# A change to a kernel

A Trainium2 kernel in Tile. Each change is traced through the code before it is run; then its result is given, and at the end why.

## The inputs

From the reference program:

~~~python
D_MODEL = 1024
BATCH = 1
SEQ = 128
DEPTH = 1
DEC_BATCH = 1
DEC_SEQ = 2048
PAST_LEN = 128
GRID_W = 64
N_DN_HEADS = 4
DN_HEAD_K = 128
DN_HEAD_V = 128
QK_WIDTH = N_DN_HEADS * DN_HEAD_K
DN_WIDTH = N_DN_HEADS * DN_HEAD_V
N_FOURIER_GROUPS = 4
FOURIER_GROUP = 128
FOURIER_WIDTH = N_FOURIER_GROUPS * FOURIER_GROUP
MIX_WIDTH = DN_WIDTH + FOURIER_WIDTH
N_DIR = 2
CONV_K = 3
CHUNK = 64
D_FF = -(-8 * D_MODEL // (3 * 256)) * 256
QKV_WIDTH = 2 * QK_WIDTH + DN_WIDTH
IN_SPLITS = [QKV_WIDTH, QKV_WIDTH + DN_WIDTH, QKV_WIDTH + DN_WIDTH + N_DIR * N_DN_HEADS,
             QKV_WIDTH + DN_WIDTH + 2 * N_DIR * N_DN_HEADS]
IN_COLS = QKV_WIDTH + DN_WIDTH + 2 * N_DIR * N_DN_HEADS + FOURIER_WIDTH
RMS_EPS = 1e-6
kernel_name = "hybrid_deltanet_fourier_diffusion_step"
_drawn_inputs = setup_inputs
def setup_inputs(seed: int = 0) -> dict:
    key = jax.random.key(seed)
    ks = jax.random.split(key, 24)
    nrm = lambda k, s, sc: jax.random.normal(k, s, jnp.float32) * sc
    L, D, H = DEPTH, D_MODEL, N_DN_HEADS
    state_shape = (DEC_BATCH, L, H, DN_HEAD_K, DN_HEAD_V)
    dt = jnp.exp(jax.random.uniform(ks[13], (L, N_DIR, H), jnp.float32,
                                    np.log(1e-3), np.log(1e-1)))
    return {
        "x_prompt": nrm(ks[0], (BATCH, SEQ, D), 1.0),
        "x_sample": nrm(ks[1], (DEC_BATCH, DEC_SEQ, D), 1.0),
        "c": nrm(ks[2], (DEC_BATCH, D), 1.0),
        "state_dn_fwd": nrm(ks[3], state_shape, DN_HEAD_K ** -0.5),
        "state_dn_bwd": nrm(ks[4], state_shape, DN_HEAD_K ** -0.5),
        "c_ctx": nrm(ks[5], (D,), 1.0),
        "w_ada": nrm(ks[6], (L, D, 6 * D), D ** -0.5),
        "b_ada": nrm(ks[7], (L, 6 * D), 0.02),
        "g_mix": 1.0 + nrm(ks[8], (L, D), 0.02),
        "w_in": nrm(ks[9], (L, D, IN_COLS), D ** -0.5),
        "w_conv": nrm(ks[10], (L, CONV_K, QKV_WIDTH), CONV_K ** -0.5),
        "a_log": jnp.log(jax.random.uniform(ks[11], (L, N_DIR, H), jnp.float32, 1.0, 16.0)),
        "dt_bias": dt + jnp.log(-jnp.expm1(-dt)),
        "g_o": 1.0 + nrm(ks[12], (L, DN_HEAD_V), 0.02),
        "w_fno": nrm(ks[14], (L, N_FOURIER_GROUPS, FOURIER_GROUP, FOURIER_GROUP), FOURIER_GROUP ** -0.5),
        "w_out": nrm(ks[15], (L, MIX_WIDTH, D), MIX_WIDTH ** -0.5),
        "g_ffn": 1.0 + nrm(ks[16], (L, D), 0.02),
        "w_gu": nrm(ks[17], (L, D, 2 * D_FF), D ** -0.5),
        "w_down": nrm(ks[18], (L, D_FF, D), D_FF ** -0.5),
        "g_final": 1.0 + nrm(ks[19], (D,), 0.02),
    }
def setup_inputs(seed=0):
    import zlib
    import numpy as np
    out = dict(_drawn_inputs(seed))
    spreads = {}
    factors = {'state_dn_fwd': 5.427, 'state_dn_bwd': 5.266, 'g_o': 8.0, 'g_ffn': 4.241, 'g_final': 2.797}
    for name, (base, spread) in spreads.items():
        noise = np.random.default_rng([zlib.crc32(name.encode()), seed]).standard_normal(out[name].shape)
        drawn = base * np.exp(spread * noise) if base else spread * noise
        out[name] = __import__('jax').numpy.asarray(drawn.astype(out[name].dtype))
    for name, factor in factors.items():
        out[name] = (out[name] * factor).astype(out[name].dtype)
    return out
~~~

## The kernel

This version passes the check below. Parts that the changes do not touch are left out, as marked.

~~~python
from collections import deque
from contextlib import ExitStack, contextmanager
from functools import partial
from itertools import chain
import numpy as np
import concourse.bass as bass
import concourse.tile as tile
from concourse import mybir
F32 = mybir.dt.float32
F32R = mybir.dt.float32r
I32 = mybir.dt.int32
AF = mybir.ActivationFunctionType
ALU = mybir.AluOpType
PSUM = bass.MemoryType.PSUM
DRAM = bass.MemoryType.DRAM
P = 128
D = 1024
KT = D // P
NS = 2048
NP = 128
N = NS + NP
NT = N // P
CH = 64
NC = N // CH
H = 4
DFF = 2816
FT = DFF // P
EPS = 1e-6
FW = 528
# ... lines 30 to 35 stand in the diff
    def put(group, name, m):
        CONSTS[name] = (group, sum(x.shape[1] for x in parts[group]), m.shape[1])
        parts[group].append(np.asarray(m, np.float64).astype(np.float32))
    put("all", "ident", np.eye(P))
    put("all", "ones", np.ones((P, P)))
    i = np.arange(P)
    same = (i[:, None] // CH) == (i[None, :] // CH)
    fwd, bwd = same & (i[:, None] <= i[None, :]), same & (i[:, None] >= i[None, :])
    swap = (i + CH) % P
    put("gates", "tri_f", fwd)
    put("gates", "tri_b", bwd)
    put("gates", "tri_fs", fwd[:, swap])
    put("gates", "tri_bs", bwd[:, swap])
    put("gates", "blk", same)
    put("gates", "half0", np.repeat((i < CH)[:, None], P, 1))
    put("gates", "half1", np.repeat((i >= CH)[:, None], P, 1))
    put("gates", "sel0", i[:, None] == (i % CH)[None, :])
    put("gates", "sel1", i[:, None] == CH + (i % CH)[None, :])
    c = np.arange(CH)
    put("all", "mask_f", np.tile(np.where(c[None, :] >= c[:, None], 0.0, -1e30), (2, 1)))
    put("all", "mask_b", np.tile(np.where(c[None, :] <= c[:, None], 0.0, -1e30), (2, 1)))
    a64 = 2 * np.pi * ((c[:, None] * c[None, :]) % CH) / CH
    half = np.concatenate([np.cos(a64[:, :32]), np.cos(a64[:, 32:33]), np.sin(a64[:, 1:32])], 1)
    put("fourier", "col_dft", np.kron(np.eye(2), half).reshape(P, 2, 16, 4).transpose(0, 2, 1, 3).reshape(P, P))
# ... lines 60 to 62 left out
    put("fourier", "row_c", np.kron(np.cos(a32), np.eye(4)) * s)
    put("fourier", "row_ns", -np.kron(np.sin(a32), np.eye(4)) * s)
    put("fourier", "row_32", np.tile(np.concatenate([np.cos(a32), -np.sin(a32)], 1) * s, (4, 1)))
    a128 = 2 * np.pi * ((i[:, None] * i[None, :]) % P) / P
    put("fourier", "dft", np.concatenate([np.cos(a128), np.sin(a128)], 1))
    put("fourier", "ndft_s", -np.sin(a128))
    return {k: np.concatenate(v, 1) for k, v in parts.items()}
CONST_ARRAYS = _consts()
LANE_ID = np.tile(np.eye(CH, dtype=np.float32).reshape(1, 8, 1, 8, CH), (2, 1, 8, 1, 1)).reshape(P, 8, CH)
class K:
    def __init__(self, tc, A):
        self.tc, self.nc, self.A = tc, tc.nc, A
# ... lines 75 to 81 left out
    def run(self, steps):
        for _ in steps:
            pass
    def c(self, name):
        group, at, w = CONSTS[name]
        return self.cst[group][:, at:at + w]
    def load_consts(self, pool, group):
        t = pool.tile([P, CONST_ARRAYS[group].shape[1]], F32, name="const_" + group, bufs=1)
        self.nc.sync.dma_start(t, self.A["const_" + group])
        self.cst[group] = t
    def pool(self, ctx, name, bufs=1, side=None, **kw):
        return ctx.enter_context(self.tc.tile_pool(name=name, bufs=bufs, side=side, reuse_waits="tile", **kw))
    def mm(self, out, lhsT, rhs, start=True, stop=True):
        self.nc.tensor.matmul(out, lhsT=lhsT, rhs=rhs, start=start, stop=stop)
    def tr(self, out, in_):
        self.nc.tensor.transpose(out=out, in_=in_, identity=self.c("ident")[:in_.shape[0], :in_.shape[0]])
    def tt(self, out, a, b, op, eng=None):
        (eng or self.nc.vector).tensor_tensor(out=out, in0=a, in1=b, op=op)
    def ts(self, out, a, s1, op0, s2=None, op1=None, eng=None):
        kw = {} if op1 is None else {"op1": op1}
        (eng or self.nc.vector).tensor_scalar(out=out, in0=a, scalar1=s1, scalar2=s2, op0=op0, **kw)
    def stt(self, out, a, s, b, op0, op1):
        self.nc.vector.scalar_tensor_tensor(out=out, in0=a, scalar=s, in1=b, op0=op0, op1=op1)
    def act(self, out, in_, f=AF.Copy, **kw):
        self.nc.scalar.activation(out=out, in_=in_, func=f, **kw)
    def bank(self, tag):
        return self.ps.tile([P, 512], F32, tag=tag, name=tag, bufs=self.banks[tag])
    def split(self, hi, lo, src, eng=None, copy=None):
        if copy:
            copy.tensor_copy(hi, src)
        else:
            self.act(hi, src)
        self.tt(lo, src, hi.bitcast(F32), ALU.subtract, eng=eng)
# ... lines 115 to 118 left out
        self.tt(out, x, nh.to_broadcast(list(x.shape)), ALU.pow, eng=self.nc.gpsimd)
    def rstd(self, x, junk):
        ss = self.small.tile([P, 1], F32, tag="ss", name="ss", bufs=4)
        self.act(junk, x, AF.Square, accum_out=ss)
        self.ts(ss, ss, 1.0 / D, ALU.mult, EPS, ALU.add, eng=self.nc.gpsimd)
        r = self.small.tile([P, 1], F32, tag="rstd", name="rstd", bufs=4)
        self.rsqrt(r, ss)
        return r
    def build(self):
        tc = self.tc
        with ExitStack() as ctx:
            self.const = self.pool(ctx, "const", side="left")
            self.small = self.pool(ctx, "small", 2, side="left")
            self.dram = ctx.enter_context(tc.tile_pool(name="dram", bufs=1, space=DRAM))
# ... lines 133 to 137 left out
    def psum(self, *banks):
        self.banks = dict(zip(("m", "acc", "tr"), banks))
        with self.tc.tile_pool(name="ps", bufs=2, space=PSUM, reuse_waits="tile") as self.ps:
            yield
    def setup(self):
        nc, A, const = self.nc, self.A, self.const
        self.cst = {}
        cond = const.tile([P, KT, 2], F32, name="cond")
        nc.sync.dma_start(cond, A["condT"])
        cs = const.tile([P, KT, 2], F32, name="cs")
        self.act(cs, cond, AF.Silu)
# ... lines 149 to 151 left out
        self.split(self.cs4[:, :, 0:2], self.cs4[:, :, 2:4], cs)
# ... lines 153 to 157 left out
        nc.sync.dma_start(self.b_ada, A["b_adaT"])
        self.gains = const.tile([P, 2, KT], F32, name="gains")
        nc.sync.dma_start(self.gains, A["gainsT"])
        self.mod_cols = const.tile([P, 2, 2, KT, 2], F32, name="mod_cols")
        self.g_o = const.tile([P, 1], F32, name="g_o")
        nc.sync.dma_start(self.g_o, A["g_o"])
        self.wconv = const.tile([P, 12, 3], F32, name="wconv")
        nc.sync.dma_start(self.wconv, A["w_convT"])
        d = self.dram.tile
        self.hT = d([2, P, KT, N], F32, name="hT")
        self.f_d = d([N, 512], F32, name="f_d")
        self.z_d = d([2, N, 2, P], F32, name="z_d")
        self.pk_d = d([NC, P, 1024], F32, name="pk_d")
        self.a_d = d([NC, 2, P, P], F32, name="a_d")
        self.l_d = d([2, 4, 4, 2, 2, 2, CH, CH], F32, name="l_d")
        self.t_d = d([2, 2, 4, 4, 2, 2, CH, CH], F32, name="t_d")
        self.lp_d = d([2, 2, 2, 2, CH, CH], F32, name="lp_d")
        self.tp_d = d([2, 2, 2, 2, CH, CH], F32, name="tp_d")
        self.rows_d = d([2, 2, NC, 2, CH], F32, name="rows_d")
        self.srow_d = d([2, 2, 64, P], F32, name="srow_d")
# ... lines 178 to 184 stand in the diff
        v = self.small.tile([P, KT, 4], F32, tag="modv", name="modv", bufs=1)
        for a in range(0, D, 512):
            ps = self.bank(bank)
            col = part * D + a
            for k in range(KT):
                hi, lo, raw = next(tiles)
                w = raw.shape[1]
                if k % w == 0:
                    src = A["w_ada"][k * P:(k + w) * P, col:col + 512]
                    nc.sync.dma_start(raw, src.rearrange("(k p) c -> p k c", p=P))
                self.split(hi, lo, raw[:, k % w], *engs)
                self.mm(ps[:4], self.cs4[:, k], hi, start=(k == 0), stop=False)
                self.mm(ps[:4], self.cs2[:, k], lo, start=False, stop=(k == KT - 1))
                yield
            row = self.stage.tile([4, 512], F32, tag="st", name="row")
            self.act(row, ps[:4])
            pt = self.bank("tr")
            for n in range(4):
                self.tr(pt[:, n * 4:n * 4 + 4], row[:, n * P:(n + 1) * P])
            self.act(v[:, a // P:a // P + 4].rearrange("p k r -> p (k r)"), pt[:, :16])
        bias = self.b_ada[:, part * KT:(part + 1) * KT].unsqueeze(2).to_broadcast([P, KT, 2])
        self.tt(v[:, :, 0:2], v[:, :, 0:2], v[:, :, 2:4], ALU.add)
        return v[:, :, 0:2], bias
    def ada_tiles(self):
        while True:
            raw = self.stage.tile([P, 2, 512], F32, tag="st", name="w_raw")
            for _ in range(2):
                w = self.stage.tile([P, 2, 512], F32R, tag="ada", name="w_ada", bufs=2)
                yield w[:, 0], w[:, 1], raw
    def mod_columns(self, which, *source):
        a, b = self.mod_cols[:, which, 0], self.mod_cols[:, which, 1]
        for part, out in ((0, b), (1, a)):
            v, bias = yield from self.mod_part(which * 3 + part, *source)
            self.tt(out, v, bias, ALU.add)
        self.ts(a, a, 1.0, ALU.add)
        self.tt(a, a, self.gains[:, which].unsqueeze(2).to_broadcast([P, KT, 2]), ALU.mult)
    def load_split(self, hi, lo, src, width, raw_p, tag, *engs):
        raw = raw_p.tile([P, width], F32, tag=tag, name="w_raw")
# ... lines 223 to 229 stand in the diff
            sl = slice(g * 512, (g + 1) * 512)
            self.act(xn[:, sl], x[:, sl], AF.Copy, scale=rstd)
        return xn, h
    def norm_T(self, xn, h, which, r, hi, lo):
        for g in range(2):
            ps = self.bank("tr")
            for j in range(4):
                k = g * 4 + j
                self.tr(ps[:, j * P:(j + 1) * P], xn[:, k * P:(k + 1) * P])
            for j in range(4):
                k = g * 4 + j
                a, b = (self.mod_cols[:, which, i, k, r:r + 1] for i in range(2))
                if j < 2:
# ... lines 243 to 250 stand in the diff
            with self.psum(3, 3, 2):
                self.phase_ab()
            with self.psum(4, 2, 2):
                self.scan1()
                self.scan2()
    def phase_ab(self):
        nc, A = self.nc, self.A
        with ExitStack() as left:
            self.stage = self.pool(left, "stage", 3, side="left")
            self.wp = self.pool(left, "w_in", side="left")
            wk = self.w_half(1)
            self.hb = self.pool(left, "hb", 16, side="left")
            wq, ahead = self.phase_a(wk)
            self.gates()
            inv = self.inv = self.pool(self.inv_ctx, "inv", side="right")
            self.sets = [inv.tile([P, 2, 2, 4, 4, 2], F32, name=f"set{i}") for i in range(2)]
            self.setp = inv.tile([P, 2, 2, 2, 2], F32, name="setp")
            with ExitStack() as right:
                ahead = self.qk_pass(self.pool(right, "work_b", 2, side="right"), wq, wk, ahead)
            wv, wz = self.w_half(1), self.w_half(0)
            self.run(self.load_halves(wv, D, nc.gpsimd))
            self.run(self.load_halves(wz, D + 512))
            with ExitStack() as right:
                self.v_pass(self.pool(right, "work_v", 2, side="right"), wv, wz, ahead)
    def w_half(self, half):
        return [[self.wp.tile([P, 512], F32R, tag=f"w{half}{i}{k}", name="w_in") for k in range(KT)] for i in "hl"]
    def load_halves(self, w, col, *engs):
        for k in range(0, KT, 2):
            raw = self.stage.tile([P, 2, 512], F32, tag="st", name="w_raw")
            src = self.A["w_in"][k * P:(k + 2) * P, col:col + 512]
            self.nc.sync.dma_start(raw, src.rearrange("(k p) c -> p k c", p=P))
            for i in range(2):
                self.split(w[0][k + i], w[1][k + i], raw[:, i], *engs)
            yield
    def phase_a(self, wk):
        nc, A = self.nc, self.A
        self.ab = self.stage.tile([P, NT, 16], F32, name="ab", bufs=1)
        with ExitStack() as ctx:
            wp = self.pool(ctx, "wf", side="right")
            work = self.pool(ctx, "work_a", 2, side="right")
            def tiles():
                while True:
                    for hi, lo in zip(*self.w_half(0)):
                        yield hi, lo, self.hb.tile([P, 1, 512], F32, tag="hb", name="w_raw")
            qk = self.load_halves(wk, 512)
            for i, _ in enumerate(self.mod_columns(0, tiles(), "m")):
# ... lines 297 to 299 left out
            wh = [wp.tile([P, FW], F32R, name=f"wfh{k}") for k in range(KT)]
            wl = [wp.tile([P, FW], F32R, name=f"wfl{k}") for k in range(KT)]
            for k in range(KT):
                self.load_split(wh[k], wl[k], A["w_in"][k * P:(k + 1) * P, 2048:2048 + FW], FW, self.stage, "st")
# ... lines 304 to 306 left out
            for n, t in enumerate([16] + list(range(16))):
                rows = slice(t * P, (t + 1) * P)
                x = work.tile([P, D], F32, tag="x", name="x")
                nc.sync.dma_start(x, A["x"][rows])
                hi = work.tile([P, KT, P], F32R, tag="hi", name="hi")
                lo = work.tile([P, KT, P], F32R, tag="lo", name="lo")
                self.norm_T(*self.norm(x, 0, work), 0, int(t == 16), hi, lo)
                nc.scalar.dma_start(self.hT[0, :, :, rows], hi.bitcast(F32))
                nc.gpsimd.dma_start(self.hT[1, :, :, rows], lo.bitcast(F32))
                f = work.tile([P, 512], F32, tag="f", name="f")
                for a, b in ((0, 264), (264, FW)):
                    ps = self.bank("acc")
                    for k in range(KT):
                        self.mm(ps[:, :b - a], hi[:, k], wh[k][:, a:b], start=(k == 0), stop=False)
                        self.mm(ps[:, :b - a], hi[:, k], wl[k][:, a:b], start=False, stop=False)
                        self.mm(ps[:, :b - a], lo[:, k], wh[k][:, a:b], start=False, stop=(k == KT - 1))
# ... lines 323 to 326 left out
                nc.gpsimd.dma_start(self.f_d[rows], f)
# ... lines 328 to 332 left out
    def gates(self):
        nc, A, const = self.nc, self.A, self.const
        W = [P, 2, 2, NC]
        self.beta = self.stage.tile(W, F32, name="beta", bufs=1)
        self.g = self.stage.tile(W, F32, name="g", bufs=1)
# ... lines 338 to 340 left out
        self.gl = const.tile([P, 2, 2, 2, NC], F32, name="gl")
        self.nsr = const.tile(W, F32, name="nsr")
        self.qs = const.tile([P, 2, NC], F32, name="qs")
        with ExitStack() as ctx:
            wk = self.pool(ctx, "work_g", side="right")
            self.load_consts(wk, "gates")
            t4 = lambda name: wk.tile([P, 4, NC], F32, name=name)
            gsc = wk.tile([P, 4, 2, NT, 2], F32, name="gsc")
            dtb = wk.tile([P, 4], F32, name="dtb")
            ea = wk.tile([P, 4], F32, name="ea")
            for h in range(2):
                hs = slice(h * CH, (h + 1) * CH)
                for dst, src in ((dtb, "dt_bias"), (ea, "a_log")):
                    nc.sync.dma_start(dst[hs], A[src].rearrange("(q h) -> h q", h=2)[h].partition_broadcast(CH))
            for c in range(2):
                ps = self.bank("m")
                self.mm(ps[:, :NT * 16], self.c(f"sel{c}"), self.ab.rearrange("p t x -> p (t x)"))
                v = ps[:, :NT * 16].rearrange("x (t q p h) -> x q p t h", q=4, p=2, h=2)
                for h in range(2):
                    hs = slice(h * CH, (h + 1) * CH)
# ... lines 361 to 365 left out
            self.tt(a, a, bc4(dtb), ALU.add)
            ab = wk.tile([P, 2, 4, NC], F32, name="ab_abs")
# ... lines 368 to 372 left out
            self.ts(y, t, 2.0, ALU.add)
            nc.vector.reciprocal(out=y, in_=y)
            self.tt(y, y, t, ALU.mult)
            self.tt(y2, y, y, ALU.mult)
            self.ts(pl, y2, 1.0 / 17, ALU.mult)
            for k in (15, 13, 11, 9, 7, 5, 3):
                self.stt(pl, pl, 1.0 / k, y2, ALU.add, ALU.mult)
            self.stt(pl, pl, 1.0, y, ALU.add, ALU.mult)
            self.ts(a, a, 0.0, ALU.max)
            self.stt(pl, pl, 2.0, a, ALU.mult, ALU.add)
            self.ts(ea, ea, -1.0, ALU.mult)
            self.tt(la, pl, bc4(ea), ALU.mult)
            self.ts(y, b, 0.0, ALU.is_ge)
            self.tt(y, y, tb, ALU.max)
            self.ts(y2, tb, 1.0, ALU.add)
            nc.vector.reciprocal(out=y2, in_=y2)
            self.tt(self.beta.rearrange("p d q c -> p (d q) c"), y, y2, ALU.mult)
            half, full = 2 * NC, 4 * NC
            lall = la.rearrange("p q c -> p (q c)")
            ps, ps2 = self.bank("m"), self.bank("m")
            for d, n in enumerate("fb"):
                lad = lall[:, d * half:(d + 1) * half]
                self.mm(ps[:, d * half:(d + 1) * half], self.c(f"tri_{n}"), lad)
                self.mm(ps[:, full + d * half:full + (d + 1) * half], self.c(f"tri_{n}s"), lad)
            self.mm(ps[:, 2 * full:3 * full], self.c("blk"), lall)
            for h in range(2):
                self.mm(ps2[:, h * full:(h + 1) * full], self.c(f"half{h}"), lall)
# ... lines 400 to 402 left out
            pt = self.bank("tr")
            gr = wk.tile([half, 2, P], F32, name="gr")
            for d in range(2):
                self.tr(pt[:half, d * P:(d + 1) * P], g[:, d * half:(d + 1) * half])
# ... lines 407 to 413 left out
            dl = wk.tile([P, full], F32, name="dl")
# ... lines 415 to 425 left out
        tiles = []
# ... lines 427 to 440 left out
    def project(self, tiles, width, w, col):
        ps = self.bank("acc")
        o = ps[:, :width]
        for k in range(KT):
            hi, lo = tiles[k][0][:, :width], tiles[k][1][:, :width]
            wh, wl = (x[k][:, col:col + P] for x in w)
# ... lines 447 to 450 left out
    def conv_silu(self, pool, ps, segs, n, silu):
        w = self.wconv
        width = segs[-1][0] + segs[-1][1] + segs[-1][3]
        raw = pool.tile([P, BW + NP], F32, tag="conv", name="conv_in")
        ys = [pool.tile([P, BLK], F32, tag="y", name="y", bufs=3) for _ in segs]
        for (off, m, _, _), y in zip(segs, ys):
            self.act(y[:, :m], ps[:, off:off + m], AF.Copy, scale=w[:, n, 1:2])
        self.act(raw[:, :width], ps[:, :width])
        for (off, m, left, right), y, out in zip(segs, ys, silu()):
# ... lines 460 to 464 left out
    def qk_pass(self, work, wq, wk, ahead):
        nc, sets, setp = self.nc, self.sets, self.setp
        late = deque()
        for n, b in enumerate(ORDER):
# ... lines 469 to 475 left out
            def outs(q, slot):
                kqs[q].extend(work.tile([P, 4, 4, CH], F32, tag="kq", name="kq", bufs=3)
# ... lines 478 to 482 left out
            left = [4, 4]
# ... lines 484 to 529 left out
    def pair_products(self, work, n, c0, m, kq, dT, q, ssk):
# ... lines 531 to 535 left out
        ps = self.bank("m")
        for c in range(m):
            lo, hi = ps[0:CH, c * P:(c + 1) * P], ps[CH:P, c * P:(c + 1) * P]
# ... lines 539 to 557 left out
        one = self.c("ones")[:, 0:1]
# ... lines 559 to 563 left out
    def scales(self, work, c0, m, st, ssk):
# ... lines 565 to 572 left out
        for d in range(2):
            s0, s1 = (st[:, i, d].rearrange("p c q -> p q c") for i in range(2))
# ... lines 575 to 579 left out
        ps = self.bank("m")
        self.tr(ps[:m, :P], cols)
        r = pool.tile([P, P], F32, tag="rows", name="rows")
# ... lines 583 to 595 left out
    def invert(self, s):
        nc, pool, st = self.nc, self.inv, self.sets[s]
# ... lines 598 to 600 left out
        raw = pool.tile([P, CH, CH], F32, tag="inv_a", name="inv_a")
# ... lines 602 to 606 left out
        tmp = pool.tile([P, 1024], F32, tag="inv_m", name="inv_m")
# ... lines 608 to 625 left out
    def invert_prompt(self):
        nc, A, pool, st = self.nc, self.A, self.inv, self.setp
        self.rows_of(pool, st.rearrange("p s d c q -> p (s d c q)"), self.sprow_d.rearrange("s u x -> (s u) x"))
        rows = self.sprow_d.rearrange("s (d u) (h i) -> s d (u h) i", d=2, h=2)
        sc = pool.tile([P, 2, CH], F32, tag="inv_s", name="inv_s")
        tb = pool.tile([P, 8], F32, tag="inv_tb", name="inv_tb")
        raw = pool.tile([P, CH, CH], F32, tag="inv_a", name="inv_a")
        tp = self.tp_d.rearrange("d c q h j i -> d (c q h) j i")
# ... lines 634 to 643 left out
        tmp = pool.tile([P, 1024], F32, tag="inv_m", name="inv_m")
# ... lines 645 to 664 left out
    def v_pass(self, work, wv, wz, ahead):
        nc, A = self.nc, self.A
        late = deque()
        for n in [7] + list(range(7)):
# ... lines 669 to 673 left out
            if n == 0:
                groups.append((32, 2, work.tile([P, 2, H, CH], F32, tag="vtp", name="vtp", bufs=1)))
# ... lines 676 to 686 left out
            for t, off in toks:
                ps = self.bank("acc")
                for k in range(KT):
                    hi, lo = (x[:, off:off + P] for x in tiles[k])
                    wh, wl = wz[0][k], wz[1][k]
# ... lines 692 to 724 left out
    def scan1(self):
        nc, A, ctx = self.nc, self.A, self.c_ctx
# ... lines 727 to 741 left out
        for d in range(2):
            for h in range(H):
                st = self.states[d, h] = sp.tile([P, P], F32, tag=f"S{d}{h}", name="S")
                nc.gpsimd.memset(st, 0.0)
        self.steps([(s, 32 + s, 33 - s) for s in range(2)], (0.9, 0.9, 0.9))
        for d in range(2):
            for h in range(H):
                nc.sync.dma_start(A["s_out"][d, h], self.states[d, h])
                st = self.states[d, h] = sp.tile([P, P], F32, tag=f"S{d}{h}", name="S")
# ... lines 751 to 759 left out
        self.wk = self.pool(self.c_ctx, "work_c", 2, side="right")
# ... lines 761 to 776 left out
    def chunk_step(self, d, c, slot):
# ... lines 778 to 783 left out
        src = self.t_d[n // 4, d, n % 4, c0 % 4:c0 % 4 + 2] if c < 32 else self.tp_d[d]
# ... lines 785 to 797 left out
        lo, hi = slice(0, CH), slice(CH, P)
        def pair(q):
            s0, s1 = self.states[d, 2 * q], self.states[d, 2 * q + 1]
# ... lines 801 to 809 left out
            part = o[:, q] if first else sp.tile([P, P], F32, tag=f"o{d}{q}", name="o_part")
# ... lines 811 to 822 left out
            for h2, (st, src) in enumerate(((s0, b0), (s1, b1))):
                new = sp.tile([P, P], F32, tag=f"S{d}{2 * q + h2}", name="S")
                self.stt(new, st, self.gl[:, h2, d, q, c:c + 1], src, ALU.mult, ALU.add)
                self.states[d, 2 * q + h2] = new
            self.tt(o[:, q], o[:, q], bo, ALU.add)
            if not first:
                self.tt(o[:, q], o[:, q], part, ALU.add, eng=nc.gpsimd)
        return [pair(q) for q in range(2)]
    def mod_gate(self, which, tiles, *source):
        v, bias = yield from self.mod_part(3 * which + 2, tiles, *source)
        gate = self.small.tile([P, 2, KT], F32, tag="gate", name="gate", bufs=1)
        self.tt(gate.rearrange("p r k -> p k r"), v, bias, ALU.add)
        pt = self.bank("tr")
        self.tr(pt[:2 * KT, :P], gate.rearrange("p r k -> p (r k)"))
        rows = self.stage.tile([2 * KT, P], F32, tag="st", name="gate_rows")
        self.act(rows, pt[:2 * KT, :P])
        self.nc.scalar.dma_start(self.gate_d[which].rearrange("r (k p) -> (r k) p", p=P), rows)
    def fourier(self, g, fc, sums):
        nc, A = self.nc, self.A
        gs = slice(g * P, (g + 1) * P)
        w = fc.tile([P, P], F32, tag="w", name="w_fno")
        nc.sync.dma_start(w, A["w_fno"][g])
        f = fc.tile([P, NT, P], F32, tag="f", name="f_g")
        nc.sync.dma_start(f, self.f_d[:, gs].rearrange("(t p) d -> p t d", p=P))
# ... lines 847 to 849 left out
        mixf = fp.tile([P, N], F32, tag="mixf", name="mixf")
        pw = self.bank("acc")
# ... lines 852 to 859 left out
        pp = self.bank("acc")
# ... lines 861 to 865 left out
        for t in range(0, 16, 4):
            pc = self.bank("acc")
# ... lines 868 to 871 left out
        po = self.bank("acc")
# ... lines 873 to 877 left out
        for h in range(2):
            xy = [self.bank(sums) for _ in range(2)]
            old = []
            for n in range(9):
# ... lines 882 to 885 left out
                if n < 8:
                    j, odd = 4 * h + n // 2, n % 2
                    uv = self.channels(fp, rc[:, 8 * odd + j], minus if odd else plus)
                    at = (3 - n // 2) * P
                    old.append((xy[odd][:, at:at + P], uv[:, 0:P], uv[:, P:]))
# ... lines 891 to 894 left out
            for n in range(4):
                j, a = 4 * h + n, int(h == n == 0)
                self.tt(grid[:, :, 4 * j + a:4 * j + 4], x[:, 3 - n, :, a:], y[:, 3 - n, :, a:], ALU.add)
            for k in range(4):
                m, at = 4 - int(h == k == 0), 52 - 16 * h - k
                self.tt(grid[:, :, at:at + 4 * m - 3:4], x[:, :m, :, k].rearrange("p s r -> p r s"),
                        y[:, :m, :, k].rearrange("p s r -> p r s"), ALU.subtract)
# ... lines 902 to 907 left out
        ps = self.bank("tr")
# ... lines 909 to 912 left out
    def fouriers(self):
        self.load_consts(self.fp, "fourier")
        for g in range(4):
            yield from self.fourier(g, self.fp, "acc")
    def channels(self, fp, cols, w):
        m = cols.shape[1]
        pu = self.bank("tr")
        self.mm(pu[:m, 0:256], cols, w)
        uv = fp.tile([P, 256], F32, tag="uv", name="uv", bufs=2)
        self.act(uv[:m], pu[:m, 0:256])
        return uv
    def load_wout(self, wo, raw):
        nc, A = self.nc, self.A
        self.woh = [wo.tile([P, D], F32R, name=f"woh{k}") for k in range(KT)]
        self.wol = [wo.tile([P, D], F32R, name=f"wol{k}") for k in range(KT)]
        for k in range(KT):
            w = raw.tile([P, D], F32, tag="wst", name="w_raw")
            nc.sync.dma_start(w, A["w_out"][k * P:(k + 1) * P])
            if k < H:
                self.act(self.woh[k], w, AF.Copy, scale=self.g_o)
                self.stt(self.wol[k], w, self.g_o, self.woh[k].bitcast(F32), ALU.mult, ALU.subtract)
            else:
                self.split(self.woh[k], self.wol[k], w)
        self.g1 = lambda r: self.gate1(wo, r)
    def gate1(self, wo, r):
        g = wo.tile([P, D], F32, tag="g1", name="g1")
        (self.nc.sync if r else self.nc.gpsimd).dma_start(g, self.gate_d[0, r].partition_broadcast(P))
        return g
    def outputs(self):
        g1, tail, ahead = self.g1(1), None, None
        while True:
# ... lines 944 to 946 left out
            if t is None:
                break
            if ahead is None:
# ... lines 950 to 955 left out
            tmp = self.wk.tile([P, D], F32, tag="sq", name="gx")
            for i in range(2):
                sl = slice(i * 512, (i + 1) * 512)
                ps = self.bank("acc")
                for k in range(KT):
                    j = (k + H) % KT
                    self.mm(ps, mh[:, j], self.woh[j][:, sl], start=(k == 0), stop=False)
                    self.mm(ps, mh[:, j], self.wol[j][:, sl], start=False, stop=False)
                    self.mm(ps, ml[:, j], self.woh[j][:, sl], start=False, stop=(k == KT - 1))
                    yield 0.64
                    if i == 0 and k == 6 and tail:
                        tail()
                        tail = None
                        yield 1.7
                    if i == 1 and k == 0 and self.ready and self.ready[0] is not None:
                        ahead = self.mixed(self.ready[0])
                    if i == 1 and k == 5 and ahead:
                        ahead = ahead()
                        yield 0.9
                self.tt(tmp[:, sl], ps, g1[:, sl], ALU.mult)
                self.tt(x[:, sl], x[:, sl], tmp[:, sl], ALU.add)
            if t == 16:
                g1 = self.g1(0)
            rows = slice(t * P, (t + 1) * P)
            self.nc.scalar.dma_start(self.x1_d[rows], x)
# ... lines 981 to 993 stand in the diff
        mh = wk.tile([P, KT, P], F32R, tag="mh", name="mh")
        ml = wk.tile([P, KT, P], F32R, tag="ml", name="ml")
        mf = wk.tile([P, 4, P], F32, tag="mf", name="mf", bufs=1)
        nc.sync.dma_start(mf, self.mixf_d[:, :, rows].rearrange("g p t -> p g t"))
        self.split(mh[:, 4:], ml[:, 4:], mf)
        x = wk.tile([P, D], F32, tag="x", name="x_c")
        nc.sync.dma_start(x, A["x"][rows])
        os = []
        for c2 in range(2):
            c = 2 * t + c2
            o = self.o_tiles.pop(c)
            z = wk.tile([P, 2, P], F32, tag="z", name="z_s")
            nc.sync.dma_start(z, self.z_d[:, c * CH:(c + 1) * CH].rearrange("h i q v -> h i (q v)"))
            ss = self.small.tile([P, 2], F32, tag="sso", name="sso")
            junk = wk.tile([P, P], F32, tag="junk", name="junk", bufs=1)
            for q in range(2):
                self.act(junk, o[:, q], AF.Square, accum_out=ss[:, q:q + 1])
            self.stt(ss, ss, 1.0 / P, self.e2[:, :, c], ALU.mult, ALU.add)
            rw = self.small.tile([P, 2], F32, tag="rwo", name="rwo")
            self.rsqrt(rw, ss)
            for q in range(2):
                self.stt(o[:, q], o[:, q], rw[:, q:q + 1], z[:, q], ALU.mult, ALU.mult)
            os.append(o)
        def make():
            pt = self.bank("tr")
            for c2, o in enumerate(os):
                for q in range(2):
                    self.tr(pt[:, q * 256 + c2 * P:q * 256 + (c2 + 1) * P], o[:, q])
            pv = pt.rearrange("p (q c h i) -> p q h c i", q=2, c=2, h=2)
            dh = mh[:, 0:4].rearrange("p (q h) (c i) -> p q h c i", h=2, c=2)
            dl = ml[:, 0:4].rearrange("p (q h) (c i) -> p q h c i", h=2, c=2)
            for h in range(2):
                self.act(dh[:, :, 1 - h], pv[:, :, h])
# ... lines 1027 to 1122 stand in the diff
                        self.act(tmp, x, AF.Square, accum_out=ss[:, half, n:n + 1])
                        if half == 0:
                            self.tt(x, x, gf[:, cols], ALU.mult)
                            nc.gpsimd.dma_start(self.x1_d[rows, cols], x)
                            continue
                        rstd = self.small.tile([P, 1], F32, tag="rstd", name="rstd", bufs=4)
                        self.tt(rstd, ss[:, 0, n:n + 1], ss[:, 1, n:n + 1], ALU.add, eng=nc.gpsimd)
                        self.ts(rstd, rstd, 1.0 / D, ALU.mult, EPS, ALU.add, eng=nc.gpsimd)
                        self.rsqrt(rstd, rstd)
                        self.act(xs[0], xs[0], AF.Copy, scale=rstd)
                        self.stt(x, x, rstd, gf[:, cols], ALU.mult, ALU.mult)
                        eng = nc.sync if last else nc.gpsimd
                        for h in range(2):
                            eng.dma_start(A["y"][rows, h * 512:(h + 1) * 512], xs[h])
    def down(self, ps, n, ah, al, wh, wl, k):
        ts = slice(n * P, (n + 1) * P)
        self.mm(ps, ah[:, ts], wh, start=(k == 0), stop=False)
        self.mm(ps, ah[:, ts], wl, start=False, stop=False)
        self.mm(ps, al[:, ts], wh, start=False, stop=(k == FT - 1))
OUTS = {"y": (N, D), "s_out": (2, H, P, P)}
def host_arrays(i):
    f = lambda a: np.ascontiguousarray(a)
    a = {k: np.asarray(v) for k, v in i.items()}
    return {
# ... lines 1147 to 1149 left out
        "b_adaT": f(a["b_ada"][0].reshape(48, P).T),
# ... lines 1151 to 1158 left out
        "g_final": f(a["g_final"]),
        "w_gu": f(a["w_gu"][0]),
# ... lines 1161 to 1165 left out
def kernel(**inputs):
# ... lines 1167 to 1170 left out
    A = {k: nc.dram_tensor(k, v.shape, mybir.dt.from_np(v.dtype), kind="ExternalInput").ap() for k, v in arrays.items()}
    A |= {k: nc.dram_tensor(k, s, F32, kind="ExternalOutput").ap() for k, s in OUTS.items()}
    with tile.TileContext(nc, schedule_with_timeline_sim=True) as tc:
        K(tc, A).build()
# ... lines 1175 to 1177 left out
~~~

## The check

Each version is built for the chip and then run in the instruction-level simulator with its race detector on. The run must end, and the outputs must be finite and agree with the reference within bounds. A version can fail by a data race, a semaphore race, a deadlock, NaN or inf, wrong values, a read of memory that it has not written, or a refusal by the build. The simulator fills memory that was never written with NaN and refuses most reads of bytes that still belong to an earlier tile. Tile gives a tile its slot at its first write; tiles of one tag take their slots in the order in which the code first writes them, while other ready work may be reordered; a deadlock over slots is found when the kernel is built.

## Change 1, to the kernel above

~~~diff
--- before.py
+++ after.py
@@ -30,6 +30,10 @@
 BLK = 256
 BW = BLK + 2
 ORDER = [0, 7, 1, 6, 2, 5, 3, 4]
+BLOCKS = [[16, 8, 7, 9, 6, 10], [5, 11, 4, 12, 3, 13], [2, 14, 1, 15, 0]]
+FFN_AT = {t: n * P for n, t in enumerate(sum(BLOCKS, []))}
+M = 6 * P
+HM = M // 2
 CONSTS = {}
 def _consts():
     parts = {"all": [], "gates": [], "fourier": []}
@@ -178,7 +182,7 @@
         self.sprow_d = d([2, 8, P], F32, name="sprow_d")
         self.mixf_d = d([4, P, N], F32, name="mixf_d")
         self.x1_d = d([N, D], F32, name="x1_d")
-        self.h2_d = d([2, P, KT, N], F32, name="h2_d")
+        self.h2_d = d([P, KT, N], F32, name="h2_d")
         self.gate_d = d([2, 2, D], F32, name="gate_d")
     def mod_part(self, part, tiles, bank, *engs):
         nc, A = self.nc, self.A
@@ -223,7 +227,7 @@
         self.nc.sync.dma_start(raw, src)
         self.split(hi[:, :width], lo[:, :width], raw, *engs)
     def norm(self, x, which, work):
-        h = work.tile([P, KT, P], F32, tag="h", name="h", bufs=2 - which)
+        h = work.tile([P, KT, P], F32, tag="h", name="h")
         rstd = self.rstd(x, h.rearrange("p k t -> p (k t)"))
         xn = work.tile([P, D], F32, tag="sq", name="xn")
         for g in range(2):
@@ -243,8 +247,9 @@
                     self.ts(h[:, k], ps[:, j * P:(j + 1) * P], a, ALU.mult, b, ALU.add)
                 else:
                     self.act(h[:, k], ps[:, j * P:(j + 1) * P], AF.Identity, scale=a, bias=b)
-            ks = slice(g * 4, g * 4 + 4)
-            self.split(hi[:, ks], lo[:, ks], h[:, ks])
+            if hi is not None:
+                ks = slice(g * 4, g * 4 + 4)
+                self.split(hi[:, ks], lo[:, ks], h[:, ks])
     def phase_c(self):
         with ExitStack() as self.c_ctx:
             self.inv_ctx = self.c_ctx.enter_context(ExitStack())
@@ -981,13 +986,9 @@
             tail = partial(self.out_norm, t, *self.norm(x, 1, self.wk))
         tail()
     def out_norm(self, t, xn, h):
-        nc, wk = self.nc, self.wk
-        rows = slice(t * P, (t + 1) * P)
-        h2h = wk.tile([P, KT, P], F32R, tag="h2h", name="h2h", bufs=1)
-        h2l = wk.tile([P, KT, P], F32R, tag="h2l", name="h2l", bufs=1)
-        self.norm_T(xn, h, 1, int(t == 16), h2h, h2l)
-        nc.scalar.dma_start(self.h2_d[0, :, :, rows], h2h.bitcast(F32))
-        nc.gpsimd.dma_start(self.h2_d[1, :, :, rows], h2l.bitcast(F32))
+        self.norm_T(xn, h, 1, int(t == 16), None, None)
+        at = FFN_AT[t]
+        self.nc.scalar.dma_start(self.h2_d[:, :, at:at + P], h)
     def mixed(self, t):
         nc, A, wk = self.nc, self.A, self.wk
         rows = slice(t * P, (t + 1) * P)
@@ -1027,96 +1028,156 @@
                 self.tt(dl[:, :, 1 - h], pv[:, :, h], dh[:, :, 1 - h].bitcast(F32), ALU.subtract)
             return mh, ml, x
         return make
+    def ffn_inputs(self, off, sub):
+        nc = self.nc
+        names = ("h11", "T2", "T3", "T1", "h21", "h22", "T4")
+        out = {n: [self.hp.tile([P, 4, HM], F32R, tag=n + x, name="h2") for x in "hl"] for n in names}
+        for c in range(4):
+            r = []
+            for k in (c, c + 4):
+                t = self.st.tile([P, D], F32, tag="st", name="h2_raw")
+                nc.sync.dma_start(t[:, :2 * sub], self.h2_d[:, k, off:off + 2 * sub])
+                r.append(t)
+            h11, h12 = r[0][:, :sub], r[0][:, sub:2 * sub]
+            h21, h22 = r[1][:, :sub], r[1][:, sub:2 * sub]
+            def put(name, src):
+                hi, lo = out[name]
+                self.split(hi[:, c, :sub], lo[:, c, :sub], src)
+            def total(name, a, b):
+                t = self.tp.tile([P, 512], F32, tag="S", name="T")
+                self.tt(t[:, :sub], a, b, ALU.subtract)
+                put(name, t[:, :sub])
+                return t[:, :sub]
+            put("h11", h11)
+            t1 = total("T1", h12, h11)
+            t2 = total("T2", h22, t1)
+            total("T3", h22, h12)
+            total("T4", h21, t2)
+            put("h21", h21)
+            put("h22", h22)
+        return out
+    def gate_up(self, j, h2, a, sub, tag):
+        nc, A = self.nc, self.A
+        raws = []
+        for part in range(2):
+            col = part * DFF + j * P
+            raw = self.st.tile([P, KT, P], F32, tag="st", name="w_gu")
+            nc.sync.dma_start(raw, A["w_gu"][:, col:col + P].rearrange("(k p) c -> p k c", p=P))
+            flat = raw.rearrange("p k c -> p (k c)")
+            raws.extend((flat[:, :512], flat[:, 512:]))
+        g1, g2, u1, u2 = raws
+        def total(x, y, op):
+            t = self.tp.tile([P, 512], F32, tag="S", name="S")
+            self.tt(t, x, y, op)
+            return t
+        def product(ps, w, name, start=True):
+            wh = self.wp.tile([P, 512], F32R, tag="wh", name="wh")
+            wl = self.wp.tile([P, 512], F32R, tag="wl", name="wl")
+            self.split(wh, wl, w)
+            hh, hl = h2[name]
+            o = ps[:, :sub]
+            for k in range(4):
+                ws = slice(k * P, (k + 1) * P)
+                self.mm(o, wh[:, ws], hh[:, k, :sub], start=start and k == 0, stop=False)
+                self.mm(o, wh[:, ws], hl[:, k, :sub], start=False, stop=False)
+                self.mm(o, wl[:, ws], hh[:, k, :sub], start=False, stop=k == 3)
+            return o
+        x, y, z, q = (self.bank(tag) for _ in range(4))
+        v, u = (self.tp.tile([P, HM], F32, tag=n, name=n)[:, :sub] for n in "VU")
+        a1, a2 = a[:, :sub], a[:, sub:2 * sub]
+        o = product(x, g1, "h11")
+        self.act(v, o)
+        s1 = total(u2, u1, ALU.add)
+        s2 = total(s1, g1, ALU.subtract)
+        o = product(y, s2, "T2")
+        self.tt(v, v, o, ALU.add)
+        o = product(z, total(g1, u1, ALU.subtract), "T3")
+        self.tt(u, v, o, ALU.add)
+        o = product(q, s1, "T1")
+        self.tt(u, u, o, ALU.add)
+        o = product(x, g2, "h21", start=False)
+        self.act(a1, o, AF.Silu)
+        o = product(q, total(g2, s2, ALU.subtract), "h22", start=False)
+        self.tt(a2, v, o, ALU.add)
+        self.act(a2, a2, AF.Silu)
+        o = product(z, u2, "T4", start=False)
+        self.tt(v, v, o, ALU.add)
+        self.tt(a2, a2, u, ALU.mult)
+        self.tt(a1, a1, v, ALU.mult)
     def phase_d(self):
         nc, A = self.nc, self.A
-        blocks = [[16, 8, 7, 9, 6, 10], [5, 11, 4, 12, 3, 13], [2, 14, 1, 15, 0]]
-        M = 6 * P
         with ExitStack() as ctx:
-            st = self.pool(ctx, "stage_d", 3, side="left")
-            wp = self.pool(ctx, "ffn_w", 2, side="left")
-            one = self.pool(ctx, "ffn", side="left")
-            dp = self.pool(ctx, "ffn_d", 2, side="left")
+            st = self.st = self.pool(ctx, "stage_d", 3, side="left")
+            wp = self.wp = self.pool(ctx, "ffn_w", 6, side="left")
+            self.hp = self.pool(ctx, "ffn_h", side="left")
+            self.tp = self.pool(ctx, "ffn_t", 2, side="left")
             up = self.pool(ctx, "ffn_a", side="left")
-            gf = None
-            for blk in blocks:
+            off = 0
+            for blk in BLOCKS:
                 m = len(blk) * P
                 sub = m // 2
-                h2 = [one.tile([P, KT, M], F32R, tag=f"h{i}", name="h2") for i in range(2)]
-                for i in range(2):
-                    for n, t in enumerate(blk):
-                        nc.sync.dma_start(h2[i].bitcast(F32)[:, :, n * P:(n + 1) * P],
-                                          self.h2_d[i, :, :, t * P:(t + 1) * P])
-                if gf is None:
-                    gf = one.tile([P, D], F32, name="gf")
-                    nc.sync.dma_start(gf, A["g_final"].partition_broadcast(P))
+                end = blk is BLOCKS[-1]
+                h2 = self.ffn_inputs(off, sub)
+                off += m
                 acts = []
                 for j in range(FT):
                     a = up.tile([P, M], F32, tag="a", name="a", bufs=FT)
-                    for part in range(2):
-                        col = part * DFF + j * P
-                        raw = st.tile([P, KT, P], F32, tag="st", name="w_gu")
-                        nc.sync.dma_start(raw, A["w_gu"][:, col:col + P].rearrange("(k p) c -> p k c", p=P))
-                        wh = wp.tile([P, KT, P], F32R, tag="wh", name="wh")
-                        wl = wp.tile([P, KT, P], F32R, tag="wl", name="wl")
-                        self.split(wh, wl, raw)
-                        for i in range(2):
-                            ps = self.bank("m" if part else "acc")
-                            o = ps[:, :sub]
-                            ss = slice(i * sub, (i + 1) * sub)
-                            for k in range(KT):
-                                self.mm(o, wh[:, k], h2[0][:, k, ss], start=(k == 0), stop=False)
-                                self.mm(o, wh[:, k], h2[1][:, k, ss], start=False, stop=False)
-                                self.mm(o, wl[:, k], h2[0][:, k, ss], start=False, stop=(k == KT - 1))
-                            if part == 0:
-                                self.act(a[:, ss], o, AF.Silu)
-                            else:
-                                self.tt(a[:, ss], a[:, ss], o, ALU.mult)
+                    self.gate_up(j, h2, a, sub, "m" if j % 2 else "acc")
                     acts.append(a)
+                def room(name, dtype, *parts):
+                    out = []
+                    for x in parts:
+                        t = self.hp.tile([P, 4, HM], dtype, tag=x, name=name).rearrange("p k t -> p (k t)")
+                        w = M if name in ("ah", "al") else 512
+                        out.extend(t[:, i * w:(i + 1) * w] for i in range(4 * HM // w))
+                    return out
+                ahs, als = room("ah", F32R, "h22h"), room("al", F32R, "h22l")
+                tmps = room("gy", F32, "T4h", "T4l")
+                xs_ = room("x_f", F32, "h21h")
+                gs = self.hp.tile([P, 4, HM], F32, tag="h21l", name="gf").rearrange("p k t -> p (k t)")
+                gf, g2 = gs[:, :D], gs[:, D:]
+                nc.sync.dma_start(gf, A["g_final"].partition_broadcast(P))
+                if end:
+                    ehs, els = room("ah", F32R, "T1h", "T3h"), room("al", F32R, "T1l", "T3l")
                 ss = self.small.tile([P, 2, 6], F32, tag="ssf", name="ssf", bufs=1)
+                nx = 0
                 for half in range(2):
                     cols = slice(half * 512, (half + 1) * 512)
                     pss = [self.bank("acc" if n % 2 else "m") for n in range(len(blk))]
-                    last = 4 if half and blk is blocks[-1] else 0
+                    last = 4 if half and end else 0
                     ends = []
                     for k in range(FT):
-                        if k < FT - last:
-                            ah = dp.tile([P, M], F32R, tag="ah", name="ah")
-                            al = dp.tile([P, M], F32R, tag="al", name="al")
-                            wh = dp.tile([P, 512], F32R, tag="dh", name="dh")
-                            wl = dp.tile([P, 512], F32R, tag="dl", name="dl")
-                        else:
-                            i = k - FT + last
-                            if i == 0:
-                                eh, el = (one.tile([P, KT, M], F32R, tag=f"h{j}", name="a_end") for j in range(2))
-                            if i % 2 == 0:
-                                gh, gl = (wp.tile([P, 2, 512], F32R, tag=tag, name="d_end") for tag in ("wh", "wl"))
-                            ah, al, wh, wl = eh[:, i], el[:, i], gh[:, i % 2], gl[:, i % 2]
+                        i = k - FT + last
+                        ah, al = (ehs[i], els[i]) if i >= 0 else (ahs[k % 2], als[k % 2])
+                        wh = wp.tile([P, 512], F32R, tag="wh", name="dh")
+                        wl = wp.tile([P, 512], F32R, tag="wl", name="dl")
                         self.split(ah[:, :m], al[:, :m], acts[k][:, :m])
                         raw = st.tile([P, D], F32, tag="st", name="w_dn")
                         nc.sync.dma_start(raw[:, :512], A["w_down"][k * P:(k + 1) * P, cols])
                         self.split(wh, wl, raw[:, :512])
-                        if k >= FT - last:
+                        if i >= 0:
                             ends.append((ah, al, wh, wl))
                             continue
                         for n in range(len(blk)):
                             self.down(pss[n], n, ah, al, wh, wl, k)
-                    g2s = {}
+                    g2r = None
                     for n, t in enumerate(blk):
                         for i, parts in enumerate(ends):
                             self.down(pss[n], n, *parts, FT - last + i)
                         r = int(t == 16)
-                        if r not in g2s:
-                            g2s[r] = dp.tile([P, 512], F32, tag="g2", name="g2")
-                            nc.sync.dma_start(g2s[r], self.gate_d[1, r, cols].partition_broadcast(P))
+                        if r != g2r:
+                            g2r = r
+                            nc.sync.dma_start(g2, self.gate_d[1, r, cols].partition_broadcast(P))
                         rows = slice(t * P, (t + 1) * P)
-                        tmp = dp.tile([P, 512], F32, tag="gy", name="gy", bufs=6)
-                        self.tt(tmp, pss[n], g2s[r], ALU.mult)
+                        tmp = tmps[n]
+                        self.tt(tmp, pss[n], g2, ALU.mult)
                         xs = []
                         for h in range(half + 1):
                             if last:
                                 x = up.tile([P, M], F32, tag="a", name="x_f", bufs=FT)[:, :512]
                             else:
-                                x = dp.tile([P, 512], F32, tag="x", name="x_f", bufs=4)
+                                x = xs_[nx % 3]
+                                nx += 1
                             nc.sync.dma_start(x, self.x1_d[rows, h * 512:(h + 1) * 512])
                             xs.append(x)
                         self.tt(x, x, tmp, ALU.add)
~~~

### Trace

1. The diff, hunk by hunk.
- Constants: `BLOCKS`, `FFN_AT`, `M = 768`, `HM = 384`.
- `h2_d` goes from `[2, P, KT, N]` to `[P, KT, N]`.
- `norm`: tag `h` takes the pool's `bufs` (2) instead of `2 - which`.
- `norm_T`: the split is skipped when `hi is None`.
- `out_norm`: `h` is stored at column `FFN_AT[t]`, and tags `h2h` and `h2l` go.
- `ffn_inputs`: new, with 14 tags in `hp`, tag `st`, and tag `S` in `tp`.
- `gate_up`: new, with four PSUM banks of one tag and tags `wh`, `wl`, `S`, `V`, `U`.
- `phase_d`: pools change, `room` reuses the tags of the `hp` tiles, and the down product takes `ah`/`al`, `gf`, `g2`, `gy` and `x_f` from there.

2. Is the column map complete? The blocks hold 6 + 6 + 5 = 17 tiles, each of 0..16 once. `FFN_AT[16]=0`, `FFN_AT[8]=128`, and the last is `FFN_AT[0]=2048`. `off` runs 0, 768, 1536, with `m` = 768, 768, 640, ending at 2176 = N. Every column is stored by `out_norm` before `phase_d` loads it; `self.h2_d[:, :, at:at + P]` and `h` are both `[P, 8, 128]`. This closes.

3. `h` in `norm_T`: is anything unwritten? Each `k` in 0..7 is written by `ts` or `act` before the DMA on `nc.scalar` reads it. The statistic's junk output went to the same tile earlier, and Tile orders that. With two slots in `work_c` the pool gains 4096 bytes and loses the two 4096-byte tiles `h2h` and `h2l`. No fault here.

4. Is the seven-product algebra right? Take A = [[g1, g2], [u1, u2]] and B = [[h11, h12], [h21, h22]].
- T1 = h12 - h11, T2 = h22 - T1, T3 = h22 - h12, T4 = h21 - T2.
- S1 = u1 + u2, S2 = S1 - g1, S3 = g1 - u1, S4 = g2 - S2.
- `v` = g1·h11, then `v` += S2·T2.
- `u` = v + S3·T3 + S1·T1, which is the up half for the second tokens.
- Bank `x` gains g2·h21, so it holds g1·h11 + g2·h21, the first gate half.
- Bank `q` holds S1·T1 + S4·h22, and `v` plus that is the second gate half.
- Bank `z` holds S3·T3 + u2·T4, and `v` plus that is the first up half.
These are the Winograd identities with the sign of T4 turned, so the values are correct.

5. PSUM bits: `product(x, g2, "h21", start=False)` adds to a bank whose bits the first group set in the same columns `:sub`. The Trainium skill's PSUM page says that a matmul without `first_mm` accumulates where the bit is set, and that an engine read leaves the bits alone. No other group starts in `x`, `z` or `q` between, since a live tile keeps its bank. Width is at most 384 fp32, inside 512.

6. Are there enough banks of one tag? The `psum` call for phase d is left out. The old `pss` held three of `m` and three of `acc` at once, so each has at least three. In `gate_up`, `y` is done after `self.tt(v, v, o, ALU.add)`, before `q` is first written, so at most three are live then: `x`, `z`, `q`. Three slots from a free pool suffice.

7. Tag `S` in `ffn_inputs`, `self.pool(ctx, "ffn_t", 2, side="left")`, two slots. T1 takes slot 0. T2 takes slot 1 and reads T1. After T2's subtract and T1's own split, slot 0 is free for T3. T4 reads T2 in slot 1 and takes slot 0 after T3's split. At most two are live; this closes.

8. Tag `S` in `gate_up`, also two slots, since `total` passes no `bufs`. The first trip, j = 0:
- `s1 = total(u2, u1, ALU.add)` takes slot 0.
- `s2 = total(s1, g1, ALU.subtract)` takes slot 1.
- `product(y, s2, "T2")` splits `s2`, but `s2` is read again by `total(g2, s2, ALU.subtract)`, so slot 1 stays held.
- `total(g1, u1, ALU.subtract)` is the third `S` tile. `s1` is still due to be read in `product(q, s1, "T1")`, one product later, so slot 0 is held too.

9. Can the scheduler free a slot by moving a reader forward? Slot 0 goes free after the split of `s1` inside `product(q, s1, "T1")`. That split writes a `wh` tile and a `wl` tile. The `wh` tile of `product(z, total(g1, u1, ...), "T3")` comes before it in the code, and tiles of one tag are first written in that order. The T3 `wh` is written from the third `S` tile itself. So the chain is: third `S` needs slot 0; slot 0 needs the split of `s1`; that split's `wh` comes after T3's `wh`; T3's `wh` needs the third `S`.

10. Can slot 1 break the chain? The last reader of `s2` is the write of S4, also a tag `S` tile, which is first written after the third one. That path waits on the third tile as well. Six slots in `ffn_w` do not help, since the cycle is over the order of first writes and not over the number of `wh` slots. The cycle exists at j = 0 of the first block on every schedule.

11. Space: `stage_d` 12288, `ffn_w` 24576, `ffn_h` 14 × 6144 = 86016, `ffn_t` 4096 + 6144, `ffn_a` 67584, together 200704 bytes. The former pools sum to 194560, so growth is 6144. About 208 KiB is usable by the Trainium skill's SBUF page, which leaves about 12,100 for `const` and `small`. Their printed tiles are small (1536 for the "all" constants, 1088 for `gl`, 544 for `nsr`), but some lines are left out, so the total cannot be formed; nothing printed exceeds it.

12. The rest, briefly. `room` gives two 768-wide views per tile for `ah`, three 512-wide for `gy` (six in all) and three for `x_f`; `gs` has 1536 columns, 1024 for `gf` and 512 for `g2`. The reused tags are first written after the last products of `h2`. The last block's `ehs` and `els` have four views each. `g2` is rewritten between readers in one tile, which Tile orders. No fault shows.

13. Weighing: algebra, column map and PSUM accumulation hold. The three simultaneously live `S` tiles against two slots give a certain slot cycle, which should be reported when the kernel is built, before any value is computed. A space refusal is only a remote alternative. The forecast is a deadlock over tag `S`.

Verdict before the run: it deadlocks (chance of passing: 4 in 100).

### Result

The version deadlocked.

~~~text
DeadlockException: Deadlock detected!
Tile x_f_17899 (needed by I-18483, InstDMACopy from kernel.py::1181) is waiting for a slot of tag 'h21h' of pool 'ffn_h' (bufs=1); all of that tag's slots are held by h2_14683.
Tile gf_17900 (needed by I-17901, InstDMACopy from kernel.py::1139) is waiting for a slot of tag 'h21l' of pool 'ffn_h' (bufs=1); all of that tag's slots are held by h2_14684.
Tile w_gu_14937 (needed by I-14938, InstDMACopy from kernel.py::1065) is waiting for a slot of tag 'st' of pool 'stage_d' (bufs=3); all of that tag's slots are held by w_gu_14794, w_gu_14796, w_gu_14935.
Tile S_14842 (needed by I-14843, InstTensorTensor from kernel.py::103) is waiting for a slot of tag 'S' (without tag= or offset=, a tile's tag is its name) of pool 'ffn_t' (bufs=2); all of that tag's slots are held by S_14821, S_14823.
If the tiles on a line above must be live at the same time, raise bufs= for their tag or give some of them another tag.
  line 1234, in kernel: with tile.TileContext(nc, schedule_with_timeline_sim=True) as tc:
~~~

## Trying a fix

Steps 8 to 10 found this: S_14842, the third `S` tile, waits through the helper's line 103 while S_14821 and S_14823 (`s1`, `s2`) hold both slots. The `st`, `h21h` and `h21l` lines are work queued behind it. The T3 factor must be consumed before `s1` and `s2` exist.

~~~diff
--- before.py
+++ after.py
@@ -1088,10 +1088,10 @@
         o = product(x, g1, "h11")
         self.act(v, o)
+        o3 = product(z, total(g1, u1, ALU.subtract), "T3")
         s1 = total(u2, u1, ALU.add)
         s2 = total(s1, g1, ALU.subtract)
         o = product(y, s2, "T2")
         self.tt(v, v, o, ALU.add)
-        o = product(z, total(g1, u1, ALU.subtract), "T3")
-        self.tt(u, v, o, ALU.add)
+        self.tt(u, v, o3, ALU.add)
         o = product(q, s1, "T1")
         self.tt(u, u, o, ALU.add)
~~~

T3's factor leaves its slot at its split, so `s2` can take it; S4 takes `s1`'s slot after the T1 split. At most two `S` tiles are live. The bank order becomes `x`, `z`, `y`, `q`, still three live before `y` is released. No bytes are added and `z` is read before T4 adds. What remains is a fault hidden behind the deadlock: value bounds or a race in the reused `ffn_h` tiles. Chance of passing: 85 in 100.

The patched version stopped with an error in the simulator.

~~~text
RuntimeError: I-14882: start=False matmul into acc_14798 outside an open accumulation group in that PSUM bank (none started, already stopped, or the data belongs to another group): missing start=True?
~~~

### A second try, on top of the first

The run ends in the simulator, so the slot deadlock is gone and a fault that it hid now shows. `acc_14798` numbers right after the raw tile `w_gu_14796` of j = 0, so it is likely `x`, the first bank taken. `product(x, g1, "h11")` ends its group with `stop=k == 3`; `product(x, g2, "h21", start=False)` then issues I-14882 with `start=False` into that closed group. The bits would permit the addition, but the check demands an open group. The same slip stands at `q` with "h22" and `z` with "T4". Every product must be a complete group. Clearing `stop` instead would have `v` and `u` read from open groups, which no passing line shows allowed. So the three sums move to SBUF, in `a1`, `a2`, `v` and `u`, keeping seven products.

~~~diff
--- before.py
+++ after.py
@@ -1071,38 +1071,39 @@
             self.tt(t, x, y, op)
             return t
-        def product(ps, w, name, start=True):
+        def product(w, name):
             wh = self.wp.tile([P, 512], F32R, tag="wh", name="wh")
             wl = self.wp.tile([P, 512], F32R, tag="wl", name="wl")
             self.split(wh, wl, w)
             hh, hl = h2[name]
-            o = ps[:, :sub]
+            o = self.bank(tag)[:, :sub]
             for k in range(4):
                 ws = slice(k * P, (k + 1) * P)
-                self.mm(o, wh[:, ws], hh[:, k, :sub], start=start and k == 0, stop=False)
+                self.mm(o, wh[:, ws], hh[:, k, :sub], start=k == 0, stop=False)
                 self.mm(o, wh[:, ws], hl[:, k, :sub], start=False, stop=False)
                 self.mm(o, wl[:, ws], hh[:, k, :sub], start=False, stop=k == 3)
             return o
-        x, y, z, q = (self.bank(tag) for _ in range(4))
         v, u = (self.tp.tile([P, HM], F32, tag=n, name=n)[:, :sub] for n in "VU")
         a1, a2 = a[:, :sub], a[:, sub:2 * sub]
-        o = product(x, g1, "h11")
+        o = product(g1, "h11")
         self.act(v, o)
-        o3 = product(z, total(g1, u1, ALU.subtract), "T3")
+        o = product(g2, "h21")
+        self.tt(a1, v, o, ALU.add)
+        self.act(a1, a1, AF.Silu)
+        o3 = product(total(g1, u1, ALU.subtract), "T3")
         s1 = total(u2, u1, ALU.add)
         s2 = total(s1, g1, ALU.subtract)
-        o = product(y, s2, "T2")
+        o = product(s2, "T2")
         self.tt(v, v, o, ALU.add)
         self.tt(u, v, o3, ALU.add)
-        o = product(q, s1, "T1")
+        o = product(s1, "T1")
+        self.tt(a2, v, o, ALU.add)
+        self.tt(v, u, o, ALU.add)
+        o = product(total(g2, s2, ALU.subtract), "h22")
+        self.tt(a2, a2, o, ALU.add)
+        self.act(a2, a2, AF.Silu)
+        o = product(u2, "T4")
         self.tt(u, u, o, ALU.add)
-        o = product(x, g2, "h21", start=False)
-        self.act(a1, o, AF.Silu)
-        o = product(q, total(g2, s2, ALU.subtract), "h22", start=False)
-        self.tt(a2, v, o, ALU.add)
-        self.act(a2, a2, AF.Silu)
-        o = product(z, u2, "T4", start=False)
-        self.tt(v, v, o, ALU.add)
-        self.tt(a2, a2, u, ALU.mult)
-        self.tt(a1, a1, v, ALU.mult)
+        self.tt(a2, a2, v, ALU.mult)
+        self.tt(a1, a1, u, ALU.mult)
     def phase_d(self):
         nc, A = self.nc, self.A
~~~

Each product opens with `start` at k = 0 and closes at k = 3, so no closed group is reentered. At most two banks are live, `o3` beside T2, and at most two `S` tiles. `a1` is g1·h11 + g2·h21; `a2` adds S1·T1 and S4·h22 to the old `v`; `v` ends as the second up half and `u` as the first. No bytes are added. Rounding bounds and the untested down phase are the remaining risks. Chance of passing: 86 in 100.

The patched version passed the check.

The last run confirms that complete groups clear the refusal, and that deadlock, race and value checks pass; the patched version was not run on a chip. The first try's run had already shown the deadlock gone. The patch cures the slot fault for the check and keeps seven products. It gives up adding three sums in PSUM, for two more `self.tt` per `gate_up`. "Every product must be a complete group" is too strong. "The T3 factor must be consumed before `s1` and `s2` exist" is too strong as well: a third slot for tag `S` would also break the cycle, if its 2048 bytes fit, and was not tried.

## Why change 1 failed

The rule that decides the deadlock comes from the check's description: a tile gets its slot at its first write, and tiles of one tag are first written in code order. Before the change no temporary stood between `raw` and its split, so no such cycle could form.

The second fault is a rule of the simulator, shown by the first try's run: a `start=False` matmul, issued as `self.mm` issues it, needs a group still open in its bank. The old loop met it by starting at `k == 0` and stopping at `k == KT - 1` within one group. The new `product` stopped at `k == 3` and was then called again on the same bank. By the bits that step 5 cites, the chip would add there, so this refusal is the checker's.

On a chip. The build stops while the instructions are being ordered, so no program exists and nothing reaches a chip.

The trace in hindsight. The forecast of a deadlock over tag `S` was right. Steps 8 to 10 decided it and hold.

Step 5 tested `start=False` on a closed group only against PSUM bits. Its rule for the bits stands, but it did not ask whether the group was still open, and the first try's run stopped on that. Step 13 counted the PSUM accumulation as holding on that ground, so the weighing missed the simulator's refusal behind the deadlock.

Step 6 inferred the bank counts of the left-out `psum` call from the old `pss`, and step 11 rested on left-out lines for `const` and `small`. The patched version passed with the same pools, so the space sufficed; it takes its banks otherwise, so its run does not test step 6's order. Its values agree with the reference, which bears out the seven products of step 4, though with the three sums added in SBUF.

To carry over. When a helper allocates a temporary of one tag per call, list every value still to be read at each call against `bufs`. Then check whether the last reader that would free a slot must itself write a tile, of the same tag or another, that comes behind the waiting temporary or behind a tile that depends on it. When a matmul helper that issues its matmuls as `self.mm` does here is called again on a bank with `start=False`, check also that the earlier call left its group open, since the simulator refuses the matmul otherwise.
